# A change to a kernel

A Trainium2 kernel in Tile for eight cores. Each change is traced through the code before it is run; then its result is given, and at the end why.

## The inputs

From the reference program:

~~~python
D_MODEL = 1024
BATCH = 1
SEQ = 512
DEPTH = 1
EPS = 1e-6
CONV_WIDTH = D_MODEL
CONV_K = 3
GDN_HEADS = 8
GDN_DK = 128
GDN_DV = 128
GDN_CONV_K = 4
GDN_CHUNK = 64
GDN_QK = GDN_HEADS * GDN_DK
GDN_VW = GDN_HEADS * GDN_DV
D_FF = 256 * ((8 * D_MODEL // 3 + 255) // 256)
FFN_CONV_K = 3
IN_SPLITS = (CONV_WIDTH, CONV_WIDTH, CONV_WIDTH, GDN_QK, GDN_QK, GDN_VW, GDN_VW, GDN_HEADS, GDN_HEADS, D_MODEL, D_MODEL)
IN_WIDTH = sum(IN_SPLITS)
kernel_name = "hybrid_shortconv_gdn_gated_merge_convffn"
_drawn_inputs = setup_float32
def setup_float32(seed: int = 0) -> dict:
    key = jax.random.key(0)
    ks = jax.random.split(key, 16)
    f32 = jnp.float32
    nrm = lambda k, shape, scale: jax.random.normal(k, shape, f32) * scale
    x = jax.random.normal(ks[0], (BATCH, SEQ, D_MODEL), f32)
    norm_mix_g = 1.0 + nrm(ks[1], (DEPTH, D_MODEL), 0.02)
    w_in = nrm(ks[2], (DEPTH, D_MODEL, IN_WIDTH), D_MODEL ** -0.5)
    conv_a_w = nrm(ks[3], (DEPTH, CONV_K, CONV_WIDTH), CONV_K ** -0.5)
    gdn_conv_w = nrm(ks[4], (DEPTH, GDN_CONV_K, 2 * GDN_QK + GDN_VW), GDN_CONV_K ** -0.5)
    gdn_A_log = jnp.log(jax.random.uniform(ks[5], (DEPTH, GDN_HEADS), f32, 1.0, 16.0))
    dt = jnp.exp(jax.random.uniform(ks[6], (DEPTH, GDN_HEADS), f32, np.log(1e-3), np.log(1e-1)))
    gdn_dt_bias = dt + jnp.log(-jnp.expm1(-dt))
    gdn_norm_g = 1.0 + nrm(ks[7], (DEPTH, GDN_DV), 0.02)
    w_a_out = nrm(ks[8], (DEPTH, CONV_WIDTH, D_MODEL), CONV_WIDTH ** -0.5)
    w_b_out = nrm(ks[9], (DEPTH, GDN_VW, D_MODEL), GDN_VW ** -0.5)
    w_o = nrm(ks[10], (DEPTH, D_MODEL, D_MODEL), D_MODEL ** -0.5)
    norm_ffn_g = 1.0 + nrm(ks[11], (DEPTH, D_MODEL), 0.02)
    w_up = nrm(ks[12], (DEPTH, D_MODEL, 2 * D_FF), D_MODEL ** -0.5)
    ffn_conv_w = nrm(ks[13], (DEPTH, FFN_CONV_K, 2 * D_FF), FFN_CONV_K ** -0.5)
    w_down = nrm(ks[14], (DEPTH, D_FF, D_MODEL), D_FF ** -0.5)
    norm_final_g = 1.0 + nrm(ks[15], (D_MODEL,), 0.02)
    return {"x": x, "norm_mix_g": norm_mix_g, "w_in": w_in, "conv_a_w": conv_a_w,
            "gdn_conv_w": gdn_conv_w, "gdn_A_log": gdn_A_log, "gdn_dt_bias": gdn_dt_bias,
            "gdn_norm_g": gdn_norm_g, "w_a_out": w_a_out, "w_b_out": w_b_out, "w_o": w_o,
            "norm_ffn_g": norm_ffn_g, "w_up": w_up, "ffn_conv_w": ffn_conv_w, "w_down": w_down,
            "norm_final_g": norm_final_g}
def setup_float32(seed=0):
    import zlib
    import numpy as np
    out = dict(_drawn_inputs(seed))
    spreads = {}
    factors = {'gdn_norm_g': 8.0, 'norm_ffn_g': 4.185, 'norm_final_g': 2.856}
    for name, (base, spread) in spreads.items():
        noise = np.random.default_rng([zlib.crc32(name.encode()), seed]).standard_normal(out[name].shape)
        drawn = base * np.exp(spread * noise) if base else spread * noise
        out[name] = __import__('jax').numpy.asarray(drawn.astype(out[name].dtype))
    for name, factor in factors.items():
        out[name] = (out[name] * factor).astype(out[name].dtype)
    return out
def setup_inputs():
    return {k: jnp.asarray(v).astype(jnp.bfloat16) for k, v in setup_float32(0).items()}
~~~

## The kernel

This version passes the check below.

~~~python
import numpy as np
import ml_dtypes
import concourse.tile as tile
import concourse.bass as bass
from concourse import mybir
from concourse.libnrt import PhysicalAddress
from concourse.replica_groups import get_dma_mask_from_physical, logical_to_physical_core_id
BF = mybir.dt.bfloat16
F32 = mybir.dt.float32
AF = mybir.ActivationFunctionType
OP = mybir.AluOpType
GROUPS = [list(range(8))]
EPS = 1e-6
FF = 352
FT = ((0, 128), (128, 128), (256, 96))
def input_shard_spec():
    return {}
def _consts():
    i = np.arange(128)[:, None]
    j = np.arange(128)[None, :]
    def off(b, r):
        return ((i // (r * b) == j // (r * b)) & (i // b > j // b)).astype(np.float32)
    tri = (i <= j).astype(np.float32)
    posm = np.where(j < i, 0.0, 1e30)
    negm = np.where(j >= i, 0.0, -1e30)
    comb = (i % 64 == j % 64).astype(np.float32)
    parts = [off(1, 2), off(2, 4), off(8, 4), off(32, 4), tri, posm, negm, comb]
    return np.concatenate([p.astype(np.float32) for p in parts], axis=1).astype(ml_dtypes.bfloat16)
def kernel(tc, ins, outs):
    nc = tc.nc
    with tc.manual_schedule():
        _body(tc, nc, ins, outs)
def _body(tc, nc, ins, outs):
    V, S, P, T, Q = nc.vector, nc.scalar, nc.gpsimd, nc.tensor, nc.sync
    mm = T.matmul
    with tc.sbuf_pool(name="sb", bufs=1) as sb, tc.psum_pool(name="ps", bufs=8) as pp:
        def st(name, shape, dt=BF):
            return sb.tile(shape, dt, name=name)
        def t2k(name, shape, dt=F32):
            return sb.tile(shape, dt, name=name, tag="t2k", bufs=13)
        def t1k(name, shape, dt=BF):
            return sb.tile(shape, dt, name=name, tag="t1k", bufs=30)
        def bank(name, dt=F32):
            return pp.tile([128, 512 if dt == F32 else 1024], dt, name=name, tag="ps")
        def after(dma, dep):
            tc.add_manual_dep(dma.ins, dep.ins.name, mybir.DependencyInfo(mybir.DependencyClass.Sync, mybir.DependencyReason.DATA), reason="pace")
        blk = lambda t, b: t[:, b * 128:(b + 1) * 128]
        f4 = lambda t: t[:].rearrange("p b s -> p (b s)")
        v8 = lambda t: t.rearrange("p (s f) -> p s f", f=64)
        def bc(m):
            return m.unsqueeze(1).to_broadcast([128, 4, 128])
        S.preload_act_table_set("natural_log_exp_and_others")
        c_rest = nc.inline_tensor(_consts(), name="c_rest")
        x = ins["x"]
        xs = sb.tile([128, 4, 1024], BF, name="xs", tag="big8")
        for b in range(4):
            Q.dma_start(out=xs[:, b, :], in_=x[0, b * 128:(b + 1) * 128, :])
        prm0 = st("prm0", [8, 128])
        prm1 = st("prm1", [8, 128])
        S.dma_start(out=prm0[:], in_=ins["norm_mix_g"][0].rearrange("(k p) -> k p", p=128))
        S.dma_start(out=prm1[:], in_=ins["norm_ffn_g"][0].rearrange("(k p) -> k p", p=128))
        warm = t1k("warm", [128, 512])
        V.memset(warm[:], 0.0)
        ident = st("ident", [128, 128])
        P.memset(ident[:], 1.0)
        P.affine_select(ident[:], ident[:], [[-1, 128]], OP.is_equal, 0.0, base=0, channel_multiplier=1)
        onesb = st("onesb", [128, 128])
        V.memset(onesb[:], 1.0)
        epst = st("epst", [128, 1], F32)
        V.memset(epst[:], EPS)
        nhalf = st("nhalf", [128, 4], F32)
        V.memset(nhalf[:], -0.5)
        pads = {}
        for n in ("kp", "qp", "vp"):
            pads[n] = st(n, [128, 515])
            V.memset(pads[n][:, 0:3], 0.0)
        up_ = st("up_", [128, 514])
        V.memset(up_[:, 0:2], 0.0)
        pads["up_"] = up_
        pid = Q.partition_id()
        w_in = ins["w_in"][0].rearrange("(k p) c -> p k c", p=128)
        def load_w(name, col):
            t = t2k(name, [128, 8, 128], BF)
            Q.dma_start(out=t[:], in_=w_in[:, :, bass.ds(pid * 128 + col, 128)])
            return t
        wk = load_w("wk", 4096)
        wab = st("wab", [128, 8, 16])
        Q.dma_start(out=wab[:], in_=w_in[:, :, 7168:7184])
        wq = load_w("wq", 3072)
        cst = st("cst", [128, 8, 128])
        Q.dma_start(out=cst[:], in_=c_rest[:, :].rearrange("p (a b) -> p a b", b=128))
        m1, m2, m8, m32, tri, posm, negm, comb = [cst[:, a, :] for a in range(8)]
        wv = load_w("wv", 5120)
        wz = load_w("wz", 6144)
        wcg = load_w("wcg", 1024)
        wxv = load_w("wxv", 2048)
        wbg = load_w("wbg", 0)
        gng = st("gng", [128, 128])
        Q.dma_start(out=gng[:], in_=ins["gdn_norm_g"][0].partition_broadcast(128))
        wg = st("wg", [128, 8, 256])
        Q.dma_start(out=wg[:], in_=w_in[:, :, bass.ds(pid * 256 + 7184, 256)])
        pidp = P.partition_id()
        prm2 = st("prm2", [16, 128])
        P.memset(prm2[:], 0.0)
        prm3 = st("prm3", [18, 128])
        P.memset(prm3[:], 0.0)
        gcw = ins["gdn_conv_w"][0].rearrange("t (g c) -> t g c", c=1024)
        P.dma_start(out=prm2[0:12, :], in_=gcw[:, :, bass.ds(pidp * 128, 128)])
        P.dma_start(out=prm2[12:15, :], in_=ins["conv_a_w"][0][:, bass.ds(pidp * 128, 128)])
        alog = st("alog", [128, 1])
        dtb = st("dtb", [128, 1])
        P.dma_start(out=dtb[:], in_=ins["gdn_dt_bias"][0, bass.ds(pidp, 1)].partition_broadcast(128))
        P.dma_start(out=alog[:], in_=ins["gdn_A_log"][0, bass.ds(pidp, 1)].partition_broadcast(128))
        every = st("every", [128, 8, 512])
        P.memset(every[:], 0.0)
        xrow = st("xrow", [64, 1024])
        Q.dma_start(out=xrow[:], in_=x[0, bass.ds(pid * 64, 64), :])
        def load_sq(name, key):
            ts = []
            src = ins[key][0].rearrange("(k p) c -> p k c", p=128)
            for h in range(4):
                t = sb.tile([128, 2, 1024], BF, name=f"{name}{h}", tag="wbig", bufs=15)
                Q.dma_start(out=t[:], in_=src[:, 2 * h:2 * h + 2, :])
                ts += [t[:, 0, :], t[:, 1, :]]
            return ts
        wa = load_sq("wa", "w_a_out")
        wb = load_sq("wb", "w_b_out")
        wo = load_sq("wo", "w_o")
        wu = st("wu", [128, 8, 2 * FF])
        gfin = st("gfin", [128, 512])
        def load_wu(i, dep):
            wup = ins["w_up"][0].rearrange("(k p) c -> p k c", p=128)
            after(Q.dma_start(out=wu[:, :, i * FF:(i + 1) * FF], in_=wup[:, :, bass.ds(pid * FF + i * 2816, FF)]), dep)
            if i == 1:
                for h in range(2):
                    Q.dma_start(out=gfin[h * 64:(h + 1) * 64, :], in_=ins["norm_final_g"][h * 512:(h + 1) * 512].partition_broadcast(64))
        wd = {}
        wdn = ins["w_down"][0].rearrange("(r f) c -> f r c", f=FF)
        wd_list = [(t, h) for t in range(3) for h in range(4)]
        def load_wd(cnt, dep=None):
            for _ in range(cnt):
                t, h = wd_list.pop(0)
                o, n = FT[t]
                w_ = sb.tile([128, 2, 1024], BF, name=f"wd{t}_{h}", tag="wbig", bufs=15)
                d = Q.dma_start(out=w_[0:n], in_=wdn[o:o + n, 2 * h:2 * h + 2, :])
                if dep is not None:
                    after(d, dep)
                for a in range(2):
                    wd[t, 2 * h + a] = w_[0:n, a, :]
        load_wd(3)
        pw = bank("pw")
        def warm_pe(n):
            for _ in range(n):
                mm(pw[:], warm[:, 0:128], warm[:], start=True, stop=True)
        warm_pe(4)
        prmT0 = st("prmT0", [128, 8], F32)
        xT = sb.tile([128, 4, 8, 128], BF, name="xT", tag="bigx")
        ss = st("ss", [128, 4], F32)
        r = st("r", [128, 4], F32)
        rhi = st("rhi", [128, 4])
        rlo = st("rlo", [128, 4])
        junk = st("junk", [128, 1024])
        prmT2 = st("prmT2", [128, 15], F32)
        dg = st("dg", [128, 12, 128])
        KT, QT, VT, CT = (1, 4, 7, 10), (0, 3, 6, 9), (2, 5, 8, 11), (12, 13, 14)
        junk3 = st("junk3", [128, 1024])
        V.scalar_tensor_tensor(junk3[:], xs[:, 0, :], 1.0 / 1024, xs[:, 0, :], OP.mult, OP.mult, accum_out=ss[:, 0:1])
        for b in range(1, 4):
            S.activation(junk[:], xs[:, b, :], AF.Square, scale=1.0 / 32, accum_out=ss[:, b:b + 1])
        S.activation(r[:], ss[:], AF.Ln, bias=epst[:])
        S.activation(r[:], r[:], AF.Exp, scale=-0.5)
        eA = st("eA", [128, 1], F32)
        S.activation(eA[:], alog[:], AF.Exp)
        for b in range(4):
            pth = []
            for hf in range(2):
                if b >= 2 or hf == 0:
                    pt = bank(f"ptx{b}{hf}", BF)
                pth.append(pt)
                for k in range(4 * hf, 4 * hf + 4):
                    T.transpose(pt[:, k * 128:(k + 1) * 128], xs[:, b, k * 128:(k + 1) * 128], ident[:])
            if b == 0:
                p0 = bank("pt0", BF)
                T.transpose(p0[:, 0:8], prm0[:], ident[0:8, 0:8])
                V.tensor_copy(prmT0[:], p0[:, 0:8])
            for hf in range(2):
                k0 = 4 * hf
                if b == 3 and hf == 0:
                    V.tensor_copy(rhi[:], r[:])
                    V.tensor_tensor(rlo[:], r[:], rhi[:], OP.subtract)
                if b == 3 and hf == 1:
                    for k in range(4, 8):
                        S.mul(xT[:, b, k, :], pth[1][:, k * 128:(k + 1) * 128], prmT0[:, k:k + 1])
                else:
                    V.tensor_tensor(xT[:, b, k0:k0 + 4, :], pth[hf][:, k0 * 128:(k0 + 4) * 128].rearrange("p (k s) -> p k s", s=128), prmT0[:, k0:k0 + 4].unsqueeze(2).to_broadcast([128, 4, 128]), OP.mult)
            if b == 1:
                p2 = bank("pt2", BF)
                T.transpose(p2[:, 0:16], prm2[0:16, :], ident[0:16, 0:16])
                V.tensor_copy(prmT2[:], p2[:, 0:15])
        for a in KT:
            P.tensor_scalar(dg[:, a, :], ident[:], prmT2[:, a:a + 1], None, OP.mult)
        I4 = t1k("I4", [128, 4, 128])
        P.tensor_copy(I4[:], bc(ident[:]))
        pk = bank("pk")
        pab = bank("pab")
        pabv = pab[:, 0:64].rearrange("p (b c) -> p b c", c=16)
        prb = bank("prb")
        for b in range(4):
            if b == 3:
                for n in range(4):
                    mm(blk(prb, n), rhi[:, n:n + 1].to_broadcast([128, 128]), ident[:], start=True, stop=False)
                    mm(blk(prb, n), rlo[:, n:n + 1].to_broadcast([128, 128]), ident[:], start=False, stop=True)
            def k_mm():
                for k in range(8):
                    mm(blk(pk, b), wk[:, k, :], xT[:, b, k, :], start=(k == 0), stop=(k == 7))
            if b < 3:
                k_mm()
            for k in range(8):
                mm(pabv[:, b, :], xT[:, b, k, :], wab[:, k, :], start=(k == 0), stop=(k == 7))
            if b == 3:
                k_mm()
        rbc = st("rbc", [128, 512], F32)
        S.copy(rbc[:], prb[:])
        def scaled(dst, ps):
            V.tensor_tensor(pads[dst][:, 3:], ps[:], rbc[:], OP.mult)
        dtf = st("dtf", [128, 1], F32)
        V.tensor_copy(dtf[:], dtb[:])
        pidv = V.partition_id()
        ab = st("ab", [128, 2, 4], F32)
        for h in range(2):
            V.tensor_tensor(ab[:, h, :].unsqueeze(2), pabv[:, :, bass.ds(pidv + 8 * h, 1)], r[:].unsqueeze(2), OP.mult)
        za = st("za", [128, 4], F32)
        V.tensor_scalar(za[:], ab[:, 0, :], dtf[:], None, OP.add)
        scaled("kp", pk)
        aba = st("aba", [128, 4], F32)
        ea = st("ea", [128, 4], F32)
        la = st("la", [128, 4], F32)
        eb = st("eb", [128, 4], F32)
        S.activation(aba[:], za[:], AF.Abs)
        S.activation(ea[:], aba[:], AF.Exp, scale=-1.0)
        S.activation(eb[:], ab[:, 1, :], AF.Exp, scale=-1.0)
        S.activation(la[:], ea[:], AF.Ln, bias=1.0)
        S.preload_act_table_set("exp_and_others")
        for a in VT:
            V.tensor_scalar(dg[:, a, :], ident[:], prmT2[:, a:a + 1], None, OP.mult)
        sp = st("sp", [128, 4], F32)
        V.scalar_tensor_tensor(sp[:], za[:], 0.0, la[:], OP.max, OP.add)
        g = st("g", [128, 4], F32)
        V.tensor_scalar(g[:], sp[:], eA[:], -1.0, OP.mult, OP.mult)
        ghi = st("ghi", [128, 4])
        glo = st("glo", [128, 4])
        V.tensor_copy(ghi[:], g[:])
        V.tensor_tensor(glo[:], g[:], ghi[:], OP.subtract)
        beta = st("beta", [128, 4], F32)
        V.tensor_scalar(eb[:], eb[:], 1.0, None, OP.add)
        V.reciprocal(beta[:], eb[:])
        r2 = t2k("r2", [128, 512])
        P.tensor_tensor(r2[:], rbc[:], rbc[:], OP.mult)
        rcv = st("rcv", [128, 8, 64])
        rcg = st("rcg", [128, 8, 2, 64])
        orc = st("orc", [128, 8, 64])
        rb2 = st("rb2", [128, 8, 64], F32)
        arc = [st(f"ar{t}", [128, 8, 64]) for t in range(3)]
        hT = sb.tile([128, 8, 8, 64], BF, name="hT", tag="big8")
        shared = [rcv[:], rcg[:], orc[:], hT[:], rb2[:]] + [a[:] for a in arc] + [every[:]]
        with tc.collective(replica_groups=GROUPS, shared_outs=shared, sems=15) as cc:
            _main(locals())
class _NS:
    pass
def _main(env):
    e = _NS()
    e.__dict__.update(env)
    tc, nc, cc, bank, st, t1k, t2k, mm, blk, v8, f4, bc, load_wd = e.tc, e.nc, e.cc, e.bank, e.st, e.t1k, e.t2k, e.mm, e.blk, e.v8, e.f4, e.bc, e.load_wd
    V, S, P, T, Q = nc.vector, nc.scalar, nc.gpsimd, nc.tensor, nc.sync
    ident, onesb, rbc, r, r2, pads, dg, xT = e.ident, e.onesb, e.rbc, e.r, e.r2, e.pads, e.dg, e.xT
    rcv, rcg, orc, hT, rb2, arc, every = e.rcv, e.rcg, e.orc, e.hT, e.rb2, e.arc, e.every
    sems = list(cc.sems)
    def exchange(out, in_, **kw):
        s = sems.pop(0)
        inc = cc.remote_dma_broadcast_einops(out, in_, remote_sem=s, **kw)
        cc.wait_inc(s, inc, acquire=[out])
    A2A = "R p S f -> S p R f"
    box = {}
    def lazy(name, dt=F32):
        def f():
            if name not in box:
                box[name] = bank(name, dt)
            return box[name]
        return f
    pend = []
    def flush():
        while pend:
            pend.pop(0)()
    def proj_units(w, c0, psn, done):
        def u(k):
            def f():
                mm(lazy(psn)()[:], w[:, k, c0:c0 + 128], xT[:, :, k, :], start=(k == 0), stop=(k == 7))
                if k == 7:
                    pend.append(done)
            return f
        return [u(k) for k in range(8)]
    qT = st("qT", [128, 512])
    qsq = t1k("qsq", [128, 512])
    qd = st("qd", [128, 512])
    vs = st("vs", [128, 4, 128])
    vb = st("vb", [128, 4, 128])
    zs = t1k("zs", [128, 4, 128])
    zg = st("zg", [128, 4, 128])
    e2 = st("e2", [128, 4], F32)
    AT = st("AT", [128, 4, 128])
    kT = st("kT", [128, 512])
    DT = st("DT", [128, 4, 128])
    eGbc = st("eGbc", [128, 512])
    kbg = st("kbg", [128, 4, 128])
    kdec = st("kdec", [128, 4, 128])
    rkb = st("rkb", [128, 4], F32)
    kgs = st("kgs", [128, 4], F32)
    eG = st("eG", [128, 12], F32)
    pay = st("pay", [128, 8, 64])
    payg = st("payg", [128, 8, 2, 64])
    cg2 = t2k("cg2", [128, 512])
    bgt = t1k("bgt", [128, 512])
    xsT = t1k("xsT", [128, 512])
    prmT1 = st("prmT1", [128, 8], F32)
    prmT3 = st("prmT3", [128, 18], F32)
    cqs = [t1k(f"cq{j}", [128, 512]) for j in range(4)]
    def q_tap(j):
        def f():
            S.mul(cqs[j][:], pads["qp"][:, j:j + 512], e.prmT2[:, 3 * j:3 * j + 1])
            if j in (1, 3):
                P.tensor_tensor(cqs[j][:], cqs[j][:], cqs[j - 1][:], OP.add)
            if j == 3:
                P.tensor_tensor(cqs[3][:], cqs[3][:], cqs[1][:], OP.add)
        return f
    def q_done():
        S.activation(qT[:], cqs[3][:], AF.Silu)
        V.tensor_tensor(qsq[:], qT[:], qT[:], OP.mult)
        P.tensor_tensor(qd[:], qT[:], eGbc[:], OP.mult)
    def v_unit(b):
        def f():
            for j, a in enumerate(e.VT):
                mm(blk(lazy("cv")(), b), pads["vp"][:, j + b * 128:j + b * 128 + 128], dg[:, a, :], start=(j == 0), stop=(j == 3))
            if b == 3:
                S.activation(f4(vs), box["cv"][:], AF.Silu)
                for n in range(4):
                    P.tensor_scalar(vb[:, n, :], vs[:, n, :], rkb[:, n:n + 1], None, OP.mult)
        return f
    def z_unit(b, hf):
        def f():
            for k in range(4 * hf, 4 * hf + 4):
                mm(blk(lazy("pz")(), b), xT[:, b, k, :], e.wz[:, k, :], start=(k == 0), stop=(k == 7))
            if hf == 1 and b == 3:
                for n in range(4):
                    S.activation(zs[:, n, :], blk(box["pz"], n), AF.Silu, scale=r[:, n:n + 1])
                P.tensor_tensor(zg[:], zs[:], bc(e.gng[:]), OP.mult)
        return f
    kn = t1k("kn", [128, 4, 128])
    def kn_unit():
        pkn = bank("pkn", BF)
        for b in range(4):
            T.transpose(blk(pkn, b), blk(kT, b), ident[:])
        V.tensor_copy(f4(kn), pkn[:, 0:512])
        for b in range(4):
            P.tensor_scalar(kbg[:, b, :], kn[:, b, :], kgs[:, b:b + 1], None, OP.mult)
        for b in range(4):
            P.tensor_scalar(kdec[:, b, :], kn[:, b, :], eG[:, 8 + b:9 + b], None, OP.mult)
    def qq_unit():
        psq = bank("psq")
        for b in range(4):
            mm(psq[:, b:b + 1], blk(qsq, b), onesb[:, 0:1], start=True, stop=True)
        V.tensor_scalar(e2[:], psq[:, 0:4], EPS, EPS * 128.0, OP.add, OP.mult)
    def kq_unit():
        pkq = bank("pkq")
        for b in range(4):
            mm(blk(pkq, b), blk(kT, b), blk(qT, b), start=True, stop=True)
        V.tensor_tensor(f4(AT), pkq[:], f4(DT), OP.mult)
    def cg_done():
        V.tensor_tensor(cg2[:], box["pcg"][:], r2[:], OP.mult)
    ca = [t1k(f"ca{j}", [128, 512]) for j in range(3)]
    def xv_done():
        V.tensor_tensor(e.up_[:, 2:], box["pxv"][:], cg2[:], OP.mult)
    def ca_tap(j):
        def f():
            S.mul(ca[j][:], e.up_[:, j:j + 512], e.prmT2[:, 12 + j:13 + j])
            if j > 0:
                V.tensor_tensor(ca[j][:], ca[j][:], ca[j - 1][:], OP.add)
        return f
    def bg_done():
        V.tensor_tensor(bgt[:], box["pbg"][:], rbc[:], OP.mult)
        V.tensor_tensor(pay[:], v8(ca[2][:]), v8(bgt[:]), OP.mult)
        exchange(rcv[:], pay[:], rearrange=A2A)
    def g_done(i):
        def f():
            gx = t2k(f"gx{i}", [128, 512])
            V.tensor_tensor(gx[:], box[f"pg{i}"][:], rbc[:], OP.mult)
            th = S.activation(payg[:, :, i, :], v8(gx[:]), AF.Tanh, scale=0.5)
            if i == 1:
                e.load_wu(1, th)
                exchange(rcg[:].rearrange("p r a f -> p r (a f)"), payg[:].rearrange("p s a f -> p s (a f)"), rearrange=A2A)
        return f
    def misc_unit():
        pt = bank("pt3", BF)
        T.transpose(pt[:, 0:18], e.prm3[:], ident[0:18, 0:18])
        T.transpose(pt[:, 64:72], e.prm1[:], ident[0:8, 0:8])
        def done():
            V.tensor_copy(prmT3[:], pt[:, 0:18])
            V.tensor_copy(prmT1[:], pt[:, 64:72])
        pend.append(done)
    def xs_unit():
        pxs = bank("pxs", BF)
        for k in range(8):
            T.transpose(pxs[:, k * 64:(k + 1) * 64], e.xrow[:, k * 128:(k + 1) * 128], ident[0:64, 0:64])
        pend.append(lambda: V.tensor_copy(xsT[:], pxs[:, 0:512]))
    first = []
    def mix_mm(ps, w, rhs, ms, ks, start, stop):
        for m in ms:
            for k in ks:
                i = mm(ps[:, (m % 4) * 64:(m % 4 + 1) * 64], w[k][:, m * 128:(m + 1) * 128], rhs(k), start=(start and k == ks[0] and m == ms[0]), stop=(stop and k == ks[-1] and m == ms[-1]))
                first.append(i)
    K8 = list(range(8))
    v42 = lambda t: t.rearrange("p (r t f) -> p r t f", t=2, f=64)
    t1 = t2k("t1", [128, 512])
    def ya_unit(h, j):
        def f():
            ps = lazy(f"pya{h}")()
            m = 4 * h + j
            for k in K8:
                mm(ps[:, j * 64:(j + 1) * 64], e.wa[k][:, m * 128:(m + 1) * 128], rcv[:, k, :], start=(k == 0), stop=(k == 7))
            if j == 3:
                c = slice(h * 256, h * 256 + 256)
                V.scalar_tensor_tensor(v42(t1[:, c]), rcg[:, 2 * h:2 * h + 2], 1.0, v42(ps[:, 0:256]), OP.add, OP.mult)
        return f
    def fl(f):
        def g():
            flush()
            f()
        return g
    units = []
    units += proj_units(e.wq, 0, "pq", lambda: e.scaled("qp", box["pq"]))
    units += proj_units(e.wv, 0, "pv", lambda: e.scaled("vp", box["pv"]))
    units += proj_units(e.wcg, 0, "pcg", cg_done)
    units += proj_units(e.wxv, 0, "pxv", xv_done)
    units += [kn_unit]
    units += [fl(v_unit(b)) for b in range(4)]
    units += [z_unit(b, h) for b in range(4) for h in range(2)]
    units += [qq_unit, kq_unit]
    units += proj_units(e.wbg, 0, "pbg", bg_done)
    units += proj_units(e.wg, 0, "pg0", g_done(0))
    units += proj_units(e.wg, 128, "pg1", g_done(1))
    units += [misc_unit, xs_unit]
    units += [ya_unit(h, j) for h in range(2) for j in range(4)]
    units = units[::-1]
    def fill(n):
        while n > 0 and units:
            units.pop()()
            n -= 1
    fill(3)
    pck = bank("pck")
    for j, a in enumerate(e.KT):
        mm(pck[:], dg[:, a, :], pads["kp"][:, j:j + 512], start=(j == 0), stop=(j == 3))
    thk = t1k("thk", [128, 512])
    S.activation(thk[:], pck[:], AF.Tanh, scale=0.5)
    V.scalar_tensor_tensor(kT[:], thk[:], 1.0, pck[:], OP.add, OP.mult)
    fill(3)
    ghi, glo = e.ghi, e.glo
    pG = bank("pG")
    for i, gg in enumerate((ghi, glo)):
        mm(pG[:, 0:4], e.tri, gg[:], start=(i == 0), stop=(i == 1))
    for i, gg in enumerate((ghi, glo)):
        mm(pG[:, 4:8], onesb[:], gg[:], start=(i == 0), stop=(i == 1))
    pGb = bank("pGb")
    for b in range(4):
        for i, gg in enumerate((ghi, glo)):
            mm(blk(pGb, b), gg[:, b:b + 1].to_broadcast([128, 128]), e.tri, start=(i == 0), stop=(i == 1))
    G = st("G", [128, 8], F32)
    V.tensor_copy(G[:], pG[:, 0:8])
    dd = t2k("dd", [128, 4, 128])
    dt_ = t2k("dt_", [128, 4, 128])
    pGbv = pGb[:].rearrange("p (b s) -> p b s", b=4)
    gd = st("gd", [128, 4], F32)
    ksq = t1k("ksq", [128, 512])
    for b in range(4):
        V.scalar_tensor_tensor(dd[:, b, :], pGbv[:, b, :], G[:, b:b + 1], e.posm, OP.subtract, OP.max)
        if b == 1:
            V.tensor_tensor(ksq[:], kT[:], kT[:], OP.mult)
    V.tensor_tensor(gd[:], G[:, 4:8], G[:, 0:4], OP.subtract)
    D = t1k("D", [128, 4, 128])
    S.activation(D[:], dd[:], AF.Exp, scale=-1.0)
    S.activation(eGbc[:], pGb[:], AF.Exp)
    S.activation(eG[:, 0:8], G[:], AF.Exp)
    S.activation(eG[:, 8:12], gd[:], AF.Exp)
    fill(3)
    pkk = bank("pkk")
    for b in range(4):
        mm(blk(pkk, b), blk(kT, b), blk(kT, b), start=True, stop=True)
    pss = bank("pss")
    for b in range(4):
        mm(pss[:, b:b + 1], ksq[:, b * 128:(b + 1) * 128], onesb[:, 0:1], start=True, stop=True)
    sse = st("sse", [128, 4], F32)
    V.tensor_scalar(sse[:], pss[:, 0:4], 4.0 * EPS, None, OP.add)
    rk2 = st("rk2", [128, 4], F32)
    V.reciprocal(rk2[:], sse[:])
    rk = st("rk", [128, 4], F32)
    cneg = st("cneg", [128, 4], F32)
    V.scalar_tensor_tensor(cneg[:], rk2[:], -1.0, e.beta[:], OP.mult, OP.mult)
    L = t1k("L", [128, 4, 128])
    for b in range(4):
        V.scalar_tensor_tensor(L[:, b, :], blk(pkk, b), cneg[:, b:b + 1], D[:, b, :], OP.mult, OP.mult)
    Lf = [t1k(f"Lf{a}", [128, 4, 128]) for a in range(4)]
    V.tensor_tensor(Lf[0][:], L[:], bc(e.m1), OP.mult)
    flush()
    P.tensor_tensor(rk[:], sse[:], e.nhalf[:], OP.pow)
    P.tensor_tensor(Lf[2][:], L[:], bc(e.m8), OP.mult)
    P.tensor_tensor(Lf[3][:], L[:], bc(e.m32), OP.mult)
    fill(12)
    I4 = e.I4
    pV = bank("pV")
    mm(pV[:], ident[:], f4(I4), start=True, stop=False)
    for b in range(4):
        mm(blk(pV, b), Lf[0][:, b, :], ident[:], start=False, stop=(b == 3))
    Vm = t1k("Vm0", [128, 4, 128])
    S.copy(f4(Vm), pV[:])
    q_tap(0)()
    q_tap(1)()
    V.tensor_tensor(Lf[1][:], L[:], bc(e.m2), OP.mult)
    Tm = t1k("Tm0", [128, 4, 128])
    V.tensor_tensor(Tm[:], Lf[0][:], I4[:], OP.add)
    V.scalar_tensor_tensor(kgs[:], cneg[:], -1.0, eG[:, 0:4], OP.mult, OP.mult)
    V.tensor_tensor(rkb[:], rk[:], e.beta[:], OP.mult)
    flush()
    fcw = e.ins["ffn_conv_w"][0]
    for ro, co in ((0, 0), (9, 2816)):
        P.dma_start(out=e.prm3[ro:ro + 6, :], in_=fcw[:, bass.ds(e.pidp * FF + co, 256)].rearrange("t (j c) -> t j c", c=128))
        P.dma_start(out=e.prm3[ro + 6:ro + 9, 0:96], in_=fcw[:, bass.ds(e.pidp * FF + co + 256, 96)])
    for rd in range(3):
        Lo = Lf[rd + 1]
        fill(4)
        pK = bank(f"pK{rd}")
        pN = bank(f"pN{rd}")
        for b in range(4):
            mm(blk(pK, b), Lo[:, b, :], Vm[:, b, :], start=True, stop=True)
        for b in range(4):
            mm(blk(pN, b), Vm[:, b, :], Lo[:, b, :], start=True, stop=True)
        K_ = t1k(f"K{rd}", [128, 4, 128])
        N_ = t1k(f"N{rd}", [128, 4, 128])
        V.tensor_copy(f4(K_), pK[:])
        S.copy(f4(N_), pN[:])
        flush()
        if rd == 0:
            q_tap(2)()
        if rd == 1:
            ca_tap(0)()
        fill(3)
        pY = bank(f"pY{rd}")
        pZ = bank(f"pZ{rd}")
        mm(pZ[:], ident[:], f4(I4), start=True, stop=False)
        for b in range(4):
            mm(blk(pY, b), K_[:, b, :], Tm[:, b, :], start=True, stop=True)
        for b in range(4):
            mm(blk(pZ, b), N_[:, b, :], K_[:, b, :], start=False, stop=(b == 3))
        Y_ = t1k(f"Y{rd}", [128, 4, 128])
        Z_ = t1k(f"Z{rd}", [128, 4, 128])
        V.tensor_tensor(f4(Y_), pY[:], f4(Tm), OP.add)
        S.copy(f4(Z_), pZ[:])
        flush()
        if rd == 0:
            for b in range(4):
                V.scalar_tensor_tensor(dt_[:, b, :], pGbv[:, b, :], G[:, b:b + 1], e.negm, OP.subtract, OP.min)
            S.activation(DT[:], dt_[:], AF.Exp)
            q_tap(3)()
        if rd == 1:
            ca_tap(1)()
        fill(3)
        pV = bank(f"pVn{rd}")
        for b in range(4):
            mm(blk(pV, b), Y_[:, b, :], Z_[:, b, :], start=True, stop=True)
        Vm = t1k(f"Vm{rd + 1}", [128, 4, 128])
        V.tensor_copy(f4(Vm), pV[:])
        if rd < 2:
            pT = bank(f"pTn{rd}")
            for b in range(4):
                mm(blk(pT, b), Z_[:, b, :], Y_[:, b, :], start=True, stop=True)
            Tm = t1k(f"Tm{rd + 1}", [128, 4, 128])
            S.copy(f4(Tm), pT[:])
            flush()
            if rd == 0:
                S.preload_act_table_set("silu_and_others")
            if rd == 1:
                q_done()
                ca_tap(2)()
    fill(4)
    pW = bank("pW")
    for b in range(4):
        mm(blk(pW, b), Vm[:, b, :], kbg[:, b, :], start=True, stop=True)
    pU = bank("pU")
    for b in range(4):
        mm(blk(pU, b), Vm[:, b, :], vb[:, b, :], start=True, stop=True)
    W_ = t1k("W_", [128, 4, 128])
    S.copy(f4(W_), pW[:])
    U_ = t1k("U_", [128, 4, 128])
    V.tensor_copy(f4(U_), pU[:])
    fill(4)
    pS = bank("pS0")
    mm(pS[:, 0:128], kdec[:, 0, :], U_[:, 0, :], start=True, stop=True)
    pM = bank("pM")
    for n in (1, 2):
        mm(blk(pM, n), W_[:, n, :], kdec[:, n, :], start=True, stop=True)
    pR = bank("pR")
    for b in range(4):
        mm(blk(pR, b), W_[:, b, :], AT[:, b, :], start=True, stop=True)
    Sst = [None, t1k("S1", [128, 128])]
    V.tensor_copy(Sst[1][:], pS[:, 0:128])
    MT = t1k("MT", [128, 4, 128])
    for n in (1, 2):
        V.scalar_tensor_tensor(MT[:, n, :], ident[:], eG[:, 4 + n:5 + n], blk(pM, n), OP.mult, OP.subtract)
    RT = t1k("RT", [128, 512])
    V.tensor_tensor(RT[:], qd[:], pR[:], OP.subtract)
    flush()
    oT = t1k("oT", [128, 512])
    of = t1k("of", [128, 4, 128])
    so = st("so", [128, 4], F32)
    fo = st("fo", [128, 4], F32)
    junk2 = st("junk2", [128, 128])
    def o_block(b):
        pO = bank(f"pO{b}")
        mm(pO[:, 0:128], AT[:, b, :], U_[:, b, :], start=True, stop=(b == 0))
        if b > 0:
            mm(pO[:, 0:128], blk(RT, b), Sst[b][:], start=False, stop=True)
        S.activation(junk2[:], pO[:, 0:128], AF.Square, scale=128.0 ** -0.5, accum_out=so[:, b:b + 1])
        P.tensor_tensor(fo[:, b:b + 1], so[:, b:b + 1], e2[:, b:b + 1], OP.add)
        P.tensor_tensor(fo[:, b:b + 1], fo[:, b:b + 1], e.nhalf[:, 0:1], OP.pow)
        return pO
    def o_fin(b, pO):
        V.scalar_tensor_tensor(of[:, b, :], pO[:, 0:128], fo[:, b:b + 1], zg[:, b, :], OP.mult, OP.mult)
    fill(2)
    prev = o_block(0)
    for n in (1, 2):
        fill(2)
        pS = bank(f"pS{n}")
        mm(pS[:, 0:128], kdec[:, n, :], U_[:, n, :], start=True, stop=False)
        mm(pS[:, 0:128], MT[:, n, :], Sst[n][:], start=False, stop=True)
        s_ = t1k(f"S{n + 1}", [128, 128])
        V.tensor_copy(s_[:], pS[:, 0:128])
        Sst.append(s_)
        fill(1)
        nxt = o_block(n)
        o_fin(n - 1, prev)
        prev = nxt
    fill(2)
    nxt = o_block(3)
    o_fin(2, prev)
    fill(2)
    poT = bank("poT", BF)
    for b in range(3):
        T.transpose(blk(poT, b), of[:, b, :], ident[:])
    o_fin(3, nxt)
    fill(4)
    T.transpose(blk(poT, 3), of[:, 3, :], ident[:])
    oc = V.tensor_copy(oT[:], poT[:, 0:512])
    flush()
    e.load_wu(0, oc)
    exchange(orc[:], v8(oT[:]), rearrange=A2A)
    fill(1000)
    flush()
    wu = e.wu
    t2 = t2k("t2", [128, 512])
    mix = t1k("mix", [128, 8, 64])
    mixf = mix[:].rearrange("p k f -> p (k f)")
    for h in range(2):
        c = slice(h * 256, h * 256 + 256)
        pyb = bank(f"pyb{h}")
        mix_mm(pyb, e.wb, lambda k: orc[:, k, :], range(4 * h, 4 * h + 4), K8, True, True)
        V.scalar_tensor_tensor(v42(t2[:, c]), rcg[:, 4 + 2 * h:6 + 2 * h], 1.0, v42(pyb[:, 0:256]), OP.add, OP.mult)
        V.tensor_tensor(mixf[:, c], t2[:, c], t1[:, c], OP.add)
    po = [bank(f"po{h}") for h in range(4)]
    for h in range(4):
        mix_mm(po[h], e.wo, lambda k: mix[:, k, :], range(2 * h, 2 * h + 2), K8[0:4], True, False)
    x1 = t2k("x1", [128, 8, 64])
    x1f = x1[:].rearrange("p k f -> p (k f)")
    x1b = st("x1b", [128, 8, 64])
    hx = t1k("hx", [128, 8, 64])
    sq1 = t1k("sq1", [128, 8, 64])
    S.preload_act_table_set("natural_log_exp_and_others")
    for h in range(4):
        c = slice(h * 128, h * 128 + 128)
        k2 = slice(2 * h, 2 * h + 2)
        mix_mm(po[h], e.wo, lambda k: mix[:, k, :], range(2 * h, 2 * h + 2), K8[4:8], False, True)
        o_ = (h % 2) * 128
        V.scalar_tensor_tensor(x1f[:, c], po[h][:, o_:o_ + 128], 0.5, xsT[:, c], OP.mult, OP.add)
        V.tensor_tensor(hx[:, k2], x1[:, k2], prmT1[:, k2].unsqueeze(2).to_broadcast([128, 2, 64]), OP.mult)
        exchange(hT[:, k2], hx[:, k2], repeat="R p k f -> S p k R f")
        S.activation(sq1[:].rearrange("p k f -> p (k f)")[:, c], x1f[:, c], AF.Square, scale=1.0 / 32)
    V.tensor_copy(x1b[:], x1[:])
    pw = bank("pw2")
    def warm_pe(n):
        for _ in range(n):
            mm(pw[:], e.junk[:, 0:128], e.junk[:, 0:512], start=True, stop=True)
    warm_pe(2)
    pn = bank("pn")
    for k in range(8):
        mm(pn[:, 0:64], onesb[:], sq1[:, k, :], start=(k == 0), stop=(k == 7))
    rn = st("rn", [128, 64], F32)
    S.activation(rn[:], pn[:, 0:64], AF.Ln, bias=e.epst[:])
    xi = S.activation(rn[:], rn[:], AF.Exp, scale=-0.5)
    exchange(rb2[:], rn[:], repeat="R p f -> S p R f")
    S.preload_act_table_set("silu_and_others")
    warm_pe(3)
    load_wd(5, xi)
    rb2f = rb2[:].rearrange("p r f -> p (r f)")
    hv = lambda k: hT[:, k].rearrange("p r f -> p (r f)")
    cw = lambda i, t, j: prmT3[:, 9 * i + (2 * j + t if t < 2 else 6 + j):9 * i + (2 * j + t if t < 2 else 6 + j) + 1]
    def up_mm(ps, i, t, ks):
        o, n = FT[t]
        return [mm(ps[0:n, :], wu[:, k, i * FF + o:i * FF + o + n], hv(k), start=(k == 0), stop=(k == 7)) for k in ks][0]
    def evac(ps, i, t):
        n = FT[t][1]
        s_ = t1k(f"e{i}{t}", [128, 512])
        V.tensor_tensor(s_[0:n, :], ps[0:n, :], rb2f[0:n, :], OP.mult)
        return s_
    XT = [(i, t) for t in range(3) for i in range(2)]
    Y0, Y1, Y2, SG, E_ = {}, {}, {}, {}, {}
    def act_taps(q):
        i, t = XT[q]
        n = FT[t][1]
        Y0[q] = t1k(f"y0_{q}", [128, 512])
        S.mul(Y0[q][0:n, :], E_[q][0:n, :], cw(i, t, 2)[0:n])
        Y1[q] = t1k(f"y1_{q}", [128, 512])
        if q < 3:
            S.mul(Y1[q][0:n, 1:], E_[q][0:n, 0:511], cw(i, t, 1)[0:n])
            Y2[q] = t1k(f"y2_{q}", [128, 512])
            P.tensor_scalar(Y2[q][0:n, 2:], E_[q][0:n, 0:510], cw(i, t, 0)[0:n], None, OP.mult)
    def dve_taps(q):
        i, t = XT[q]
        n = FT[t][1]
        if q >= 3:
            V.tensor_scalar(Y1[q][0:n, 1:], E_[q][0:n, 0:511], cw(i, t, 1)[0:n], None, OP.mult)
            V.scalar_tensor_tensor(Y1[q][0:n, 2:], E_[q][0:n, 0:510], cw(i, t, 0)[0:n], Y1[q][0:n, 2:], OP.mult, OP.add)
    def join(q):
        i, t = XT[q]
        n = FT[t][1]
        y = Y0[q]
        if q < 3:
            V.tensor_tensor(y[0:n, 2:], y[0:n, 2:], Y2[q][0:n, 2:], OP.add)
        V.tensor_tensor(y[0:n, 1:], y[0:n, 1:], Y1[q][0:n, 1:], OP.add)
        if i == 0:
            SG[t] = t1k(f"sg{t}", [128, 512])
            S.activation(SG[t][0:n, :], y[0:n, :], AF.Silu)
        else:
            ac = t1k(f"ac{t}", [128, 512])
            op = (P if t == 1 else V).tensor_tensor(ac[0:n, :], SG[t][0:n, :], y[0:n, :], OP.mult)
            exchange(arc[t][0:n], v8(ac[0:n, :]), rearrange=A2A)
            return op
    pu = {}
    for q, (i, t) in enumerate(XT):
        if q == 0:
            pu[0], pu[1] = bank("pu0"), bank("pu1")
            for a in range(2):
                up_mm(pu[0], 0, 0, K8[2 * a:2 * a + 2])
                up_mm(pu[1], 1, 0, K8[2 * a:2 * a + 2])
            up_mm(pu[0], 0, 0, K8[4:8])
        elif q == 1:
            up_mm(pu[1], 1, 0, K8[4:8])
        else:
            pu[q] = bank(f"pu{q}")
            up_mm(pu[q], i, t, K8)
        E_[q] = evac(pu[q], i, t)
        act_taps(q)
        if q in (1, 2, 3):
            op = join(q - 1)
            if q == 2:
                load_wd(2, op)
        dve_taps(q)
        if q >= 3:
            op = join(q)
            if q == 3:
                load_wd(2, op)
    pd = bank("pd")
    for k in range(4):
        for h in range(2):
            mm(pd[h * 64:(h + 1) * 64, k * 128:(k + 1) * 128], x1b[:, h * 4 + k, :], ident[:], start=(k == 0), stop=False)
    for t, (o, n) in enumerate(FT):
        for R in range(8):
            for h in range(2):
                mm(pd[h * 64:(h + 1) * 64, :], arc[t][0:n, R, :], e.wd[t, R][:, h * 512:(h + 1) * 512], start=False, stop=(t == 2 and R == 7))
    S.preload_act_table_set("natural_log_exp_and_others")
    combf = st("combf", [128, 128], F32)
    V.tensor_copy(combf[:], e.comb)
    sf = st("sf", [128, 1], F32)
    S.activation(e.junk[:, 0:512], pd[:], AF.Square, scale=1.0 / 32, accum_out=sf[:])
    psf = bank("psf")
    mm(psf[:, 0:1], combf[:], sf[:], start=True, stop=True)
    rf = st("rf", [128, 1], F32)
    S.activation(rf[:], psf[:, 0:1], AF.Ln, bias=e.epst[:])
    S.activation(rf[:], rf[:], AF.Exp, scale=-0.5)
    fin = t1k("fin", [128, 512])
    for c in range(2):
        cs_ = slice(c * 256, c * 256 + 256)
        V.scalar_tensor_tensor(fin[:, cs_], pd[:, cs_], rf[:], e.gfin[:, cs_], OP.mult, OP.mult)
    pieces = [(slice(h * 64, h * 64 + 64), slice(c * 256, c * 256 + 256)) for c in range(2) for h in range(2)]
    fs = [sems.pop(0) for _ in pieces]
    for arm in tc.SwitchCoreId([mybir.EngineType.Pool]):
        rank = arm.logical % 8
        phys0 = logical_to_physical_core_id(arm.logical - rank, arm.node_id_4, trn_type="TRN2")
        own = logical_to_physical_core_id(arm.logical, arm.node_id_4, trn_type="TRN2")
        pa = PhysicalAddress.from_phys(phys0, node_id=arm.node_id_4)
        for f, (ps_, cs_) in zip(fs, pieces):
            cc.remote_dma(every[ps_, rank, cs_], fin[ps_, cs_], remote_sem=f, pid=pa.pnc, routing_id=pa.rid, dma_engine_mask=get_dma_mask_from_physical(own, phys0))
        if rank == 0:
            tot = 0
            for q in range(8):
                pq = logical_to_physical_core_id(arm.logical + q, arm.node_id_4, trn_type="TRN2")
                tot += bin(get_dma_mask_from_physical(pq, phys0)).count("1")
            for f, (ps_, cs_) in zip(fs, pieces):
                cc.wait_inc(f, tot, acquire=[every[ps_, :, cs_]])
    ov = e.outs[0][0].rearrange("(r s) (h f) -> h s r f", s=64, h=2)
    for a, (ps_, cs_) in enumerate(pieces):
        Q.dma_start(out=ov[a % 2][:, :, cs_], in_=every[ps_, :, cs_])
~~~

## The check

Each version is built for the chip and then run in the instruction-level simulator with its race detector on. The run must end, and the outputs must be finite and agree with the reference within bounds. A version can fail by a data race, a semaphore race, a deadlock, NaN or inf, wrong values, a read of memory that it has not written, or a refusal by the build. The simulator fills memory that was never written with NaN and refuses most reads of bytes that still belong to an earlier tile. Tile gives a tile its slot at its first write; tiles of one tag take their slots in the order in which the code first writes them, while other ready work may be reordered; a deadlock over slots is found when the kernel is built.

## Change 1, to the kernel above

~~~diff
--- before.py
+++ after.py
@@ -332,38 +332,39 @@
             if j == 3:
                 P.tensor_tensor(cqs[3][:], cqs[3][:], cqs[1][:], OP.add)
         return f
-    def q_done():
+    def q_silu():
         S.activation(qT[:], cqs[3][:], AF.Silu)
+        P.tensor_tensor(qd[:], qT[:], eGbc[:], OP.mult)
+    def qsq_op():
         V.tensor_tensor(qsq[:], qT[:], qT[:], OP.mult)
-        P.tensor_tensor(qd[:], qT[:], eGbc[:], OP.mult)
+    def vs_op():
+        S.activation(f4(vs), box["cv"][:], AF.Silu)
+        for n in range(4):
+            P.tensor_scalar(vb[:, n, :], vs[:, n, :], rkb[:, n:n + 1], None, OP.mult)
+    def zs_op():
+        for n in range(4):
+            S.activation(zs[:, n, :], blk(box["pz"], n), AF.Silu, scale=r[:, n:n + 1])
+        P.tensor_tensor(zg[:], zs[:], bc(e.gng[:]), OP.mult)
     def v_unit(b):
         def f():
             for j, a in enumerate(e.VT):
                 mm(blk(lazy("cv")(), b), pads["vp"][:, j + b * 128:j + b * 128 + 128], dg[:, a, :], start=(j == 0), stop=(j == 3))
-            if b == 3:
-                S.activation(f4(vs), box["cv"][:], AF.Silu)
-                for n in range(4):
-                    P.tensor_scalar(vb[:, n, :], vs[:, n, :], rkb[:, n:n + 1], None, OP.mult)
         return f
     def z_unit(b, hf):
         def f():
             for k in range(4 * hf, 4 * hf + 4):
                 mm(blk(lazy("pz")(), b), xT[:, b, k, :], e.wz[:, k, :], start=(k == 0), stop=(k == 7))
-            if hf == 1 and b == 3:
-                for n in range(4):
-                    S.activation(zs[:, n, :], blk(box["pz"], n), AF.Silu, scale=r[:, n:n + 1])
-                P.tensor_tensor(zg[:], zs[:], bc(e.gng[:]), OP.mult)
         return f
-    kn = t1k("kn", [128, 4, 128])
     def kn_unit():
-        pkn = bank("pkn", BF)
+        pkn = box["pkn"] = bank("pkn", BF)
         for b in range(4):
             T.transpose(blk(pkn, b), blk(kT, b), ident[:])
-        V.tensor_copy(f4(kn), pkn[:, 0:512])
-        for b in range(4):
-            P.tensor_scalar(kbg[:, b, :], kn[:, b, :], kgs[:, b:b + 1], None, OP.mult)
-        for b in range(4):
-            P.tensor_scalar(kdec[:, b, :], kn[:, b, :], eG[:, 8 + b:9 + b], None, OP.mult)
+    def kn_kbg():
+        for b in range(4):
+            V.tensor_scalar(kbg[:, b, :], blk(box["pkn"], b), kgs[:, b:b + 1], None, OP.mult)
+    def kn_kdec():
+        for b in range(4):
+            V.tensor_scalar(kdec[:, b, :], blk(box["pkn"], b), eG[:, 8 + b:9 + b], None, OP.mult)
     def qq_unit():
         psq = bank("psq")
         for b in range(4):
@@ -428,7 +429,7 @@
                 mm(ps[:, j * 64:(j + 1) * 64], e.wa[k][:, m * 128:(m + 1) * 128], rcv[:, k, :], start=(k == 0), stop=(k == 7))
             if j == 3:
                 c = slice(h * 256, h * 256 + 256)
-                V.scalar_tensor_tensor(v42(t1[:, c]), rcg[:, 2 * h:2 * h + 2], 1.0, v42(ps[:, 0:256]), OP.add, OP.mult)
+                pend.append(lambda: V.scalar_tensor_tensor(v42(t1[:, c]), rcg[:, 2 * h:2 * h + 2], 1.0, v42(ps[:, 0:256]), OP.add, OP.mult))
         return f
     def fl(f):
         def g():
@@ -439,15 +440,15 @@
     units += proj_units(e.wq, 0, "pq", lambda: e.scaled("qp", box["pq"]))
     units += proj_units(e.wv, 0, "pv", lambda: e.scaled("vp", box["pv"]))
     units += proj_units(e.wcg, 0, "pcg", cg_done)
-    units += proj_units(e.wxv, 0, "pxv", xv_done)
     units += [kn_unit]
     units += [fl(v_unit(b)) for b in range(4)]
+    units += proj_units(e.wxv, 0, "pxv", xv_done)
     units += [z_unit(b, h) for b in range(4) for h in range(2)]
     units += [qq_unit, kq_unit]
     units += proj_units(e.wbg, 0, "pbg", bg_done)
     units += proj_units(e.wg, 0, "pg0", g_done(0))
     units += proj_units(e.wg, 128, "pg1", g_done(1))
-    units += [misc_unit, xs_unit]
+    units += [misc_unit, xs_unit, flush]
     units += [ya_unit(h, j) for h in range(2) for j in range(4)]
     units = units[::-1]
     def fill(n):
@@ -461,7 +462,7 @@
     thk = t1k("thk", [128, 512])
     S.activation(thk[:], pck[:], AF.Tanh, scale=0.5)
     V.scalar_tensor_tensor(kT[:], thk[:], 1.0, pck[:], OP.add, OP.mult)
-    fill(3)
+    fill(2)
     ghi, glo = e.ghi, e.glo
     pG = bank("pG")
     for i, gg in enumerate((ghi, glo)):
@@ -493,6 +494,7 @@
     pkk = bank("pkk")
     for b in range(4):
         mm(blk(pkk, b), blk(kT, b), blk(kT, b), start=True, stop=True)
+    fill(1)
     pss = bank("pss")
     for b in range(4):
         mm(pss[:, b:b + 1], ksq[:, b * 128:(b + 1) * 128], onesb[:, 0:1], start=True, stop=True)
@@ -508,11 +510,11 @@
         V.scalar_tensor_tensor(L[:, b, :], blk(pkk, b), cneg[:, b:b + 1], D[:, b, :], OP.mult, OP.mult)
     Lf = [t1k(f"Lf{a}", [128, 4, 128]) for a in range(4)]
     V.tensor_tensor(Lf[0][:], L[:], bc(e.m1), OP.mult)
-    flush()
     P.tensor_tensor(rk[:], sse[:], e.nhalf[:], OP.pow)
     P.tensor_tensor(Lf[2][:], L[:], bc(e.m8), OP.mult)
     P.tensor_tensor(Lf[3][:], L[:], bc(e.m32), OP.mult)
-    fill(12)
+    flush()
+    fill(9)
     I4 = e.I4
     pV = bank("pV")
     mm(pV[:], ident[:], f4(I4), start=True, stop=False)
@@ -520,21 +522,34 @@
         mm(blk(pV, b), Lf[0][:, b, :], ident[:], start=False, stop=(b == 3))
     Vm = t1k("Vm0", [128, 4, 128])
     S.copy(f4(Vm), pV[:])
-    q_tap(0)()
-    q_tap(1)()
     V.tensor_tensor(Lf[1][:], L[:], bc(e.m2), OP.mult)
     Tm = t1k("Tm0", [128, 4, 128])
     V.tensor_tensor(Tm[:], Lf[0][:], I4[:], OP.add)
     V.scalar_tensor_tensor(kgs[:], cneg[:], -1.0, eG[:, 0:4], OP.mult, OP.mult)
     V.tensor_tensor(rkb[:], rk[:], e.beta[:], OP.mult)
-    flush()
-    fcw = e.ins["ffn_conv_w"][0]
-    for ro, co in ((0, 0), (9, 2816)):
-        P.dma_start(out=e.prm3[ro:ro + 6, :], in_=fcw[:, bass.ds(e.pidp * FF + co, 256)].rearrange("t (j c) -> t j c", c=128))
-        P.dma_start(out=e.prm3[ro + 6:ro + 9, 0:96], in_=fcw[:, bass.ds(e.pidp * FF + co + 256, 96)])
+    def dt_part(b0):
+        def f():
+            for b in (b0, b0 + 1):
+                V.scalar_tensor_tensor(dt_[:, b, :], pGbv[:, b, :], G[:, b:b + 1], e.negm, OP.subtract, OP.min)
+        return f
+    def dt_exp():
+        S.activation(DT[:], dt_[:], AF.Exp)
+        S.preload_act_table_set("silu_and_others")
+    def prm_dma():
+        fcw = e.ins["ffn_conv_w"][0]
+        for ro, co in ((0, 0), (9, 2816)):
+            P.dma_start(out=e.prm3[ro:ro + 6, :], in_=fcw[:, bass.ds(e.pidp * FF + co, 256)].rearrange("t (j c) -> t j c", c=128))
+            P.dma_start(out=e.prm3[ro + 6:ro + 9, 0:96], in_=fcw[:, bass.ds(e.pidp * FF + co + 256, 96)])
+    side_v = {"K0": [dt_part(0)], "Y0": [dt_part(2)], "V1": [], "K1": [kn_kbg], "Y1": [kn_kdec], "V2": [], "K2": [], "Y2": [qsq_op], "V3": []}
+    side_s = {"V0": [q_tap(0)], "N0": [q_tap(1)], "Z0": [dt_exp], "T0": [], "N1": [q_tap(2)], "Z1": [q_tap(3)], "T1": [vs_op], "N2": [q_silu], "Z2": []}
+    def side(key):
+        for t in (side_s, side_v):
+            for f in t.get(key, ()):
+                f()
+    side("V0")
     for rd in range(3):
         Lo = Lf[rd + 1]
-        fill(4)
+        fill(3)
         pK = bank(f"pK{rd}")
         pN = bank(f"pN{rd}")
         for b in range(4):
@@ -544,12 +559,9 @@
         K_ = t1k(f"K{rd}", [128, 4, 128])
         N_ = t1k(f"N{rd}", [128, 4, 128])
         V.tensor_copy(f4(K_), pK[:])
+        side(f"K{rd}")
         S.copy(f4(N_), pN[:])
-        flush()
-        if rd == 0:
-            q_tap(2)()
-        if rd == 1:
-            ca_tap(0)()
+        side(f"N{rd}")
         fill(3)
         pY = bank(f"pY{rd}")
         pZ = bank(f"pZ{rd}")
@@ -561,15 +573,9 @@
         Y_ = t1k(f"Y{rd}", [128, 4, 128])
         Z_ = t1k(f"Z{rd}", [128, 4, 128])
         V.tensor_tensor(f4(Y_), pY[:], f4(Tm), OP.add)
+        side(f"Y{rd}")
         S.copy(f4(Z_), pZ[:])
-        flush()
-        if rd == 0:
-            for b in range(4):
-                V.scalar_tensor_tensor(dt_[:, b, :], pGbv[:, b, :], G[:, b:b + 1], e.negm, OP.subtract, OP.min)
-            S.activation(DT[:], dt_[:], AF.Exp)
-            q_tap(3)()
-        if rd == 1:
-            ca_tap(1)()
+        side(f"Z{rd}")
         fill(3)
         pV = bank(f"pVn{rd}")
         for b in range(4):
@@ -582,13 +588,11 @@
                 mm(blk(pT, b), Z_[:, b, :], Y_[:, b, :], start=True, stop=True)
             Tm = t1k(f"Tm{rd + 1}", [128, 4, 128])
             S.copy(f4(Tm), pT[:])
-            flush()
-            if rd == 0:
-                S.preload_act_table_set("silu_and_others")
-            if rd == 1:
-                q_done()
-                ca_tap(2)()
-    fill(4)
+            side(f"T{rd}")
+        flush()
+        if rd == 0:
+            prm_dma()
+    fill(3)
     pW = bank("pW")
     for b in range(4):
         mm(blk(pW, b), Vm[:, b, :], kbg[:, b, :], start=True, stop=True)
@@ -597,9 +601,12 @@
         mm(blk(pU, b), Vm[:, b, :], vb[:, b, :], start=True, stop=True)
     W_ = t1k("W_", [128, 4, 128])
     S.copy(f4(W_), pW[:])
+    zs_op()
     U_ = t1k("U_", [128, 4, 128])
     V.tensor_copy(f4(U_), pU[:])
-    fill(4)
+    for j in range(3):
+        ca_tap(j)()
+    fill(3)
     pS = bank("pS0")
     mm(pS[:, 0:128], kdec[:, 0, :], U_[:, 0, :], start=True, stop=True)
     pM = bank("pM")
@@ -615,7 +622,6 @@
         V.scalar_tensor_tensor(MT[:, n, :], ident[:], eG[:, 4 + n:5 + n], blk(pM, n), OP.mult, OP.subtract)
     RT = t1k("RT", [128, 512])
     V.tensor_tensor(RT[:], qd[:], pR[:], OP.subtract)
-    flush()
     oT = t1k("oT", [128, 512])
     of = t1k("of", [128, 4, 128])
     so = st("so", [128, 4], F32)
@@ -632,7 +638,7 @@
         return pO
     def o_fin(b, pO):
         V.scalar_tensor_tensor(of[:, b, :], pO[:, 0:128], fo[:, b:b + 1], zg[:, b, :], OP.mult, OP.mult)
-    fill(2)
+    fill(1)
     prev = o_block(0)
     for n in (1, 2):
         fill(2)
@@ -642,24 +648,25 @@
         s_ = t1k(f"S{n + 1}", [128, 128])
         V.tensor_copy(s_[:], pS[:, 0:128])
         Sst.append(s_)
-        fill(1)
-        nxt = o_block(n)
         o_fin(n - 1, prev)
-        prev = nxt
-    fill(2)
+        fill(2)
+        prev = o_block(n)
+    fill(1)
     nxt = o_block(3)
     o_fin(2, prev)
+    poT = bank("poT", BF)
     fill(2)
-    poT = bank("poT", BF)
     for b in range(3):
         T.transpose(blk(poT, b), of[:, b, :], ident[:])
     o_fin(3, nxt)
-    fill(4)
+    fill(3)
     T.transpose(blk(poT, 3), of[:, 3, :], ident[:])
     oc = V.tensor_copy(oT[:], poT[:, 0:512])
+    exchange(orc[:], v8(oT[:]), rearrange=A2A)
     flush()
     e.load_wu(0, oc)
-    exchange(orc[:], v8(oT[:]), rearrange=A2A)
+    fill(16)
+    flush()
     fill(1000)
     flush()
     wu = e.wu
~~~

### Trace

Step 1. Hunks in order.
- `q_done` becomes `q_silu` and `qsq_op`. The Silu parts of `v_unit` and `z_unit` become `vs_op` and `zs_op`.
- `kn` (tag t1k) is dropped. `kn_unit` stores its bank in `box["pkn"]`; `kn_kbg` and `kn_kdec` read that bank on Vector.
- `ya_unit` defers its write of `t1` to `pend`.
- Unit order: `wxv` moves behind `v_unit`, and a `flush` follows `xs_unit`.
- Fill counts change, and one `flush` moves behind three Pool operations.
- `q_tap`, the `dt_` pieces, `dt_exp` with the table preload, and the kn pieces run from `side(...)`; `prm_dma` runs after round 0.
- `zs_op` and the three `ca_tap` calls run after `pW`; the flush behind `RT` goes.
- `o_fin(n - 1)` moves before `o_block(n)`; `poT` is created earlier.
- `exchange(orc...)` comes before the flush and `load_wu(0, oc)`; then `fill(16)` and `flush()`.

Step 2. Numbering the units. wq 1-8, wv 9-16, wcg 17-24, kn 25, v 26-29, wxv 30-37, z 38-45, qq 46, kq 47, wbg 48-55, wg0 56-63, wg1 64-71, misc 72, xs 73, flush 74, ya 75-82.
Fills:
- 3 gives 1-3; 2 gives 4-5; 3 gives 6-8; 1 gives 9; 9 gives 10-18.
- Round 0: 19-21, 22-24, 25-27. Round 1: 28-30, 31-33, 34-36. Round 2: 37-39, 40-42, 43-45.
- Then 46-48, 49-51, 52. n=1: 53-54, 55-56. n=2: 57-58, 59-60. Then 61, 62-63, 64-66, and `fill(16)` takes 67-82.
All 82 units are spent, so `fill(1000)` is empty.

Step 3. Are the pads written before their taps? `pq` ends at unit 8 and pends `scaled("qp")`. The moved `flush()` before `fill(9)` runs it, and `side("V0")` with `q_tap(0)` comes after. `pv` ends at unit 16. Unit 26 is `fl(v_unit(0))`, whose flush runs `scaled("vp")` and `cg_done` before its matmuls read `pads["vp"]`. Both reads find data.

Step 4. `xv_done` needs `cg2`, written by that same flush at unit 26. It is pended at unit 37 (round 2, first fill) and run by the `flush()` that closes round 2, which stands outside `if rd < 2`. The three `ca_tap` calls come later, after `U_`. `bg_done` reads `ca[2]`; it is pended at 55, and the next flush is the one behind `exchange(orc...)`. The chain holds.

Step 5. The kn pieces. Unit 25 runs in round 0's third fill. `kn_kbg` runs at K1 and `kn_kdec` at Y1, both in round 1, so `box["pkn"]` exists. `kgs` is written before round 0, and `eG[:, 8:12]` by the Exp of `gd`. Is the operand legal? The bank is BF, read on Vector with one PSUM tensor input and an fp32 pointer scalar, output to SBUF. The Trainium skill's PSUM page lets VectorE read any dtype at an element-aligned address and forbids only a second PSUM tensor input; block offsets are 256 bytes. The old Pool form could not have read PSUM, and no Pool line does now. `pW` reads `kbg` and `pS0` reads `kdec`, both after round 2.

Step 6. `vs_op` at T1: `cv` is complete at unit 29, in round 1's first fill; `rkb` was written before round 0. `vb` is read by `pU` later. `q_silu` at N2: `cqs[3]` is finished by `q_tap(3)` at Z1, and `eGbc` is old. `qsq_op` at Y2 precedes `qq_unit` (46). `kq_unit` (47) reads `DT`: `dt_part(0)` at K0 and `dt_part(2)` at Y0 cover b=0..3, then `dt_exp` runs at Z0. `zs_op` follows unit 45. `e2` and `zg` precede `o_block(0)` and `o_fin(0)`. Every producer precedes its reader.

Step 7. Activation tables. The preload of `silu_and_others` now follows the DT Exp at Z0. Does any Exp or Ln run after it, before the next preload? The printed calls are mul, copy, Silu, Square and the Tanh of `g_done`, which already ran under this set. The next Ln follows `preload_act_table_set("natural_log_exp_and_others")`. No Exp, Silu or Tanh changes its set in this hunk.

Step 8. PSUM slots, eight under tag `ps`. In the passing version `pGb` outlives nine later tiles (pkk, pss, pcg, pV, pK0, pN0, pY0, pZ0 and pv), so slots come from a free pool, not rotation. Live tiles by program order:
- at pss: pq, pGb, pkk, pv, pss = 5.
- at pN0: pGb, pv, pcg, pK0, pN0 = 5; at pZ0 again 5. `pGb` ends at Y0.
- at pTn0: pkn, cv, pVn0, pTn0 = 4.
- at pN1: pkn, cv, pxv, pK1, pN1 = 5; at pZ1, 5.
- at pN2: pxv, pz, pK2, pN2 = 4.
- at pU: pz, pbg, pW, pU = 4; at pR: pbg, pS0, pM, pR = 4.
- at pg1: pbg, pg0, pO3, poT, pg1 at most 5.
- at pxs: pg1, pt3, pxs = 3; at pya1: 2.
Eight is never approached, so no slot waits on a later read. `poT` is created earlier, but its first write stays in place and no other bank is first written between.

Step 9. The t1k tag has 30 slots. In round 0 the live set is about I4, cq0, cq1, Lf0-3, Vm, Tm, K, N, Y, Z: far below. Later zs, ca0-2, W_, U_, S1-3, MT, RT, of, oT, bgt and xsT replace the dead ones. For t2k (13), the first write of `dd` meets wq, wv, wz, wcg, wxv, wbg and r2 live: eight with itself. `cg2` and `dt_` come when wq is dead. Slots suffice.

Step 10. Shared banks and accumulation. `cv` and `pz` hold four blocks whose groups run one after another; a `start` clears the bits of the bank, but every earlier block's group is already complete. No other group enters those banks. Moving `wxv` touches another bank only.

Step 11. The recurrence. n=1: `pS1` reads `Sst[1]`, appends S2, `o_fin(0)`, `o_block(1)` with `Sst[1]`. n=2: `pS2` reads `Sst[2]`, appends S3, `o_fin(1)`, `o_block(2)`. Then `o_block(3)` reads `Sst[3]`, `o_fin(2)`, transposes 0-2, `o_fin(3)`, transpose 3. `prev` is right each time.

Step 12. Exchanges. The new order is orc, rcv, rcg, then four hT, rb2, three arc, and four final semaphores: 15, equal to `sems=15`. Every core runs the same order, so each index means the same exchange everywhere. Could the early wait on orc block a peer? Each core issues its orc send before any wait on it, and `oT` depends on no remote data. No cycle forms.

Step 13. `fill(16)`: units 67-71 end `pg1`; misc and xs pend; unit 74 flushes `g_done(1)`, `prmT3` and `xsT`. So rcg's exchange precedes the deferred `t1` lambdas, run by the next flush. `rcv` is exchanged before ya reads it at 75. Each lambda closes over its own call's `ps` and `c`, so h=0 and h=1 stay apart. `prm_dma` (after round 0) precedes misc (72). `load_wu(0, oc)` then `load_wu(1, th)` sit on Q with dependencies on earlier instructions, so the queue cannot wait backwards.

Step 14. Weighing. No fault was found. The riskiest new access is the Vector read of `box["pkn"]` across rounds; unit 25 in round 0's third fill, ahead of K1, closes it. The unprinted inside of `cc.wait_inc` is the remaining uncertainty. The forecast is a pass.

Verdict before the run: it passes the check (chance of passing: 88 in 100).

### Result

The version passed the check.

## Why change 1 passed

A near version read memory that it had not written, or went out of bounds:

~~~text
concourse.bass_interp.WorkerFailure: Worker process crashed during simulation: 1 (exit code 1), 2 (exit code 1), 3 (exit code 1), 4 (exit code 1), 5 (exit code 1), 6 (exit code 1), 7 (exit code 1), 8 (exit code 1)
Worker 1 raised RuntimeError: Attempt to read data for sbuf tensor qT_413 (id: 86) accessed memory that's uninitialized
(The other workers' errors are in this exception's `raised`, and on stderr.)
~~~

From that version to this one (the hunks that bear on the fault; 4 others are left out):

~~~diff
--- before.py
+++ after.py
@@ -541,6 +541,6 @@
             P.dma_start(out=e.prm3[ro:ro + 6, :], in_=fcw[:, bass.ds(e.pidp * FF + co, 256)].rearrange("t (j c) -> t j c", c=128))
             P.dma_start(out=e.prm3[ro + 6:ro + 9, 0:96], in_=fcw[:, bass.ds(e.pidp * FF + co + 256, 96)])
-    side_v = {"K0": [dt_part(0)], "Y0": [dt_part(2)], "V1": [], "K1": [kn_kbg], "Y1": [kn_kdec], "V2": [], "K2": [qsq_op], "Y2": [], "V3": []}
-    side_s = {"V0": [q_tap(0)], "N0": [q_tap(1)], "Z0": [dt_exp], "T0": [], "N1": [q_tap(2)], "Z1": [q_tap(3)], "T1": [vs_op], "N2": [q_silu], "Z2": [zs_op]}
+    side_v = {"K0": [dt_part(0)], "Y0": [dt_part(2)], "V1": [], "K1": [kn_kbg], "Y1": [kn_kdec], "V2": [], "K2": [], "Y2": [qsq_op], "V3": []}
+    side_s = {"V0": [q_tap(0)], "N0": [q_tap(1)], "Z0": [dt_exp], "T0": [], "N1": [q_tap(2)], "Z1": [q_tap(3)], "T1": [vs_op], "N2": [q_silu], "Z2": []}
     def side(key):
         for t in (side_s, side_v):
~~~

The easiest place to break is `qT`, because the diff splits `q_done` into `q_silu`, which writes `qT`, and `qsq_op`, which reads it, and schedules them from two tables. In a round the code calls `side(f"K{rd}")`, then `side(f"N{rd}")`, then `side(f"Y{rd}")`. With `"N2": [q_silu]` and `"Y2": [qsq_op]` the Silu is written before the square. `kq_unit`, unit 47, reads `qT` only after round 2.

The near version has `"K2": [qsq_op]` with the same `"N2": [q_silu]`. There `side("K2")` emits `V.tensor_tensor(qsq[:], qT[:], qT[:], OP.mult)` before any write of `qT`. That matches the message, which names `qT_413` as "uninitialized"; it does not name the reading instruction, but no other printed read of `qT` stands ahead of `q_silu`. The rule comes from the code's written order and the message: a read written ahead of its tile's first write finds no data.

The other differing hunks are not needed to explain the message. Whether any of them would fail alone is not run.

On a chip. No chip run of this version is shown, and a pass in the simulator leaves that open.

The trace in hindsight. The forecast was right. Step 6 decided it: it places `q_silu` at N2 and `qsq_op` at Y2, the pair that the near version reverses, though step 14 ranked the read of `box["pkn"]` as riskiest.

Step 8 is false in "pkn, cv, pVn0, pTn0 = 4": by program order it is 3, since `V.tensor_copy(f4(Vm), pV[:])` precedes `pTn0`. The conclusion of eight slots sufficing stands.

Step 12's "early wait on orc" and step 14's doubt rested on unprinted `cc.wait_inc`: it declares a count and holds later accesses of `orc`. The pass settles this doubt for the simulator.

To carry over. When a helper that both writes and reads a tile is split and its parts are placed in keyed side tables, order the keys by the calls in the loop body and check that the writer's key is called before the reader's.
